# Two-branch attention layer with paged decode, gated merge and feed-forward

A Trainium2 kernel in Tile, and a series of changes to it. Each change is traced through the code, then its result is given.

The kernel runs one layer over 256 prompt tokens and 64 sample tokens: normalised projections, a softmax branch with block selection and a stick-breaking branch, sigmoid gates, an output projection and a feed-forward block. Weights are loaded, split into a high and a low part and multiplied in three matmuls each (two for the sample rows of `v`), accumulated in PSUM. Each `pair` handles two decode sequences in the generators `gen_scores`, `gen_soft` and `gen_values`, with cache pages gathered by indirect DMA, and `fill` puts steps of the prompt, projection and gate generators between their steps. The PE executes in the order in which the code writes its instructions, while the other engines may be reordered within their dependencies. Slots of tagged tiles in SBUF and in the eight PSUM banks are handed on when all accesses of the earlier tile are done.

## The inputs

The reference program's inputs, by name, type and shape:

~~~text
x_prompt: float32 [1, 256, 1024]
x_sample: float32 [8, 8, 1024]
cache_moba_k: float32 [1, 80, 128, 8, 64]
cache_moba_v: float32 [1, 80, 128, 8, 64]
cache_sb_k: float32 [1, 80, 128, 8, 64]
cache_sb_v: float32 [1, 80, 128, 8, 64]
page_table: int32 [8, 8]
g_mix: float32 [1, 1024]
w_in: float32 [1, 1024, 5120]
w_branch_moba: float32 [1, 512, 1024]
w_branch_sb: float32 [1, 512, 1024]
w_out: float32 [1, 1024, 1024]
g_ffn: float32 [1, 1024]
w_ffn_gate: float32 [1, 1024, 2816]
w_ffn_up: float32 [1, 1024, 2816]
w_ffn_down: float32 [1, 2816, 1024]
g_final: float32 [1024]
~~~

## The kernel

This version passes the check below.

~~~python
import numpy as np
import concourse.bass as bass
import concourse.tile as tile
from concourse import mybir
F32 = mybir.dt.float32
F32R = mybir.dt.float32r
I32 = mybir.dt.int32
AF = mybir.ActivationFunctionType
ALU = mybir.AluOpType
AX = mybir.AxisListType
PSUM = bass.MemoryType.PSUM
P = 128
D = 1024
KD = 8
NP_ = 256
NS = 64
T = NP_ + NS
DEC_B, DEC_S = 8, 8
H, HD = 8, 64
HP = H // 2
FF = 2816
KF = FF // P
N_PAGES, PAGE = 8, 128
PAST = N_PAGES * PAGE
OWN = DEC_S
NCOL = OWN + PAST
EPS = 1e-6
NEG = -1e30
SCALE = 0.125
SB, TB, OB, DB = 1, 2, 2, 2
RB = 6
ORDERED = {mybir.EngineType.PE}
WR, WB = 3, 3
FILL = (3.3, 6.6, 3.3, 3.3, 3.3)
def r32(ap):
    return ap.bitcast(F32)
class Net:
    def __init__(self, nc, tc, I, O):
        self.nc, self.tc, self.I, self.O = nc, tc, I, O
        self.n = 0
    def uid(self, s):
        self.n += 1
        return f"{s}_{self.n}"
    def split(self, hi, lo, raw):
        self.nc.scalar.activation(hi, raw, AF.Copy)
        self.nc.vector.tensor_tensor(lo, raw, r32(hi), ALU.subtract)
    def weights(self, src, shape):
        nc = self.nc
        raw = self.wpool.tile([P, 1024], F32, name=self.uid("wr"), tag="wr", bufs=WR)
        n = int(np.prod(shape))
        nc.sync.dma_start(raw[:, :n], src)
        hi = self.wpool.tile([P, 1024], F32R, name=self.uid("wh"), tag="wh", bufs=WB)
        lo = self.wpool.tile([P, 1024], F32R, name=self.uid("wl"), tag="wl", bufs=WB)
        self.split(hi[:, :n], lo[:, :n], raw[:, :n])
        if len(shape) == 2:
            return [t[:, :n].rearrange("p (a b) -> p a b", a=shape[0]) for t in (hi, lo)]
        return [t[:, :n].rearrange("p (a b c) -> p a b c", a=shape[0], b=shape[1]) for t in (hi, lo)]
    def acc(self, ps, pairs, first=True, last=True):
        nc = self.nc
        todo = []
        for (wh, wl), (xh, xl) in pairs:
            todo += [(wh, xh), (wh, xl), (wl, xh)]
        for i, (w, x) in enumerate(todo):
            nc.tensor.matmul(ps, w, x, start=first and i == 0, stop=last and i == len(todo) - 1)
    def dense_ps(self, cols=T):
        self.turn = not self.turn
        tag, bufs = ("t", TB) if self.wide and self.turn else ("d", DB)
        return self.pp.tile([P, cols], F32, name=self.uid("dps"), tag=tag, bufs=bufs)
    def constants(self):
        nc, I, c = self.nc, self.I, self.cpool
        self.idx_k = c.tile([P, DEC_B * N_PAGES], I32, name="idx_k")
        self.idx_v = c.tile([P, 2, DEC_B], I32, name="idx_v")
        pidx = c.tile([P, 2], I32, name="pidx")
        pt_k = c.tile([P, DEC_B * N_PAGES], I32, name="pt_k")
        pt_v = c.tile([P, DEC_B], I32, name="pt_v")
        pt = I["pt"]
        nc.sync.dma_start(pidx, I["c_pidx"])
        nc.sync.dma_start(pt_k, bass.AP(tensor=pt.tensor, offset=pt.offset, ap=[[0, P], [1, DEC_B * N_PAGES]]))
        nc.sync.dma_start(pt_v, bass.AP(tensor=I["ptT"].tensor, offset=I["ptT"].offset,
                                        ap=[[DEC_B, N_PAGES], [0, 16], [1, DEC_B]]))
        nc.vector.tensor_scalar(self.idx_k, pt_k, PAGE, None, op0=ALU.mult)
        nc.vector.tensor_tensor(self.idx_k, self.idx_k, pidx[:, 0:1].to_broadcast([P, DEC_B * N_PAGES]), ALU.add)
        for h in range(2):
            nc.vector.tensor_scalar(self.idx_v[:, h], pt_v, 32, h, op0=ALU.mult, op1=ALU.add)
            nc.vector.tensor_tensor(self.idx_v[:, h], self.idx_v[:, h], pidx[:, 1:2].to_broadcast([P, DEC_B]), ALU.add)
    def constants2(self):
        nc, I, c = self.nc, self.I, self.cpool
        self.ident = c.tile([P, P], F32, name="ident")
        self.ones = c.tile([P, P], F32, name="ones")
        self.cosr = c.tile([P, T], F32, name="cosr")
        self.sinr = c.tile([P, T], F32, name="sinr")
        self.rstd = c.tile([P, T], F32, name="rstd")
        self.rtok = c.tile([P, 4], F32, name="rtok")
        self.diag = c.tile([P, 2, P], F32, name="diag")
        self.small = c.tile([P, 24 + 2 * OWN + 4 + 1], F32, name="small")
        nc.sync.dma_start(self.small, I["c_small"])
        self.g_mix, self.g_ffn, self.g_fin = (self.small[:, 8 * i:8 * i + 8] for i in range(3))
        self.own_mask = [self.small[:, 24 + OWN * i:24 + OWN * (i + 1)] for i in range(2)]
        self.order = self.small[:, 24 + 2 * OWN:24 + 2 * OWN + 4]
        self.eps = self.small[:, 24 + 2 * OWN + 4:24 + 2 * OWN + 5]
        nc.vector.memset(self.ones, 1.0)
    def constants3(self):
        nc, I = self.nc, self.I
        nc.sync.dma_start(self.cosr, I["c_cos"])
        nc.sync.dma_start(self.sinr, I["c_sin"])
        nc.sync.dma_start(self.ident, I["c_ident"])
        nc.sync.dma_start(self.diag, I["c_diag"])
    def rms(self, sq, out):
        ps = self.dense_ps()
        for k in range(KD):
            self.nc.tensor.matmul(ps, self.ones, sq[:, k], start=k == 0, stop=k == KD - 1)
        self.rsqrt(ps, out)
    def add_square(self, acc, x, first):
        nc = self.nc
        if first:
            nc.scalar.activation(acc, x, AF.Square)
            return
        sq = self.stg.tile([P, T], F32, name=self.uid("sq"), tag="y", bufs=3)
        nc.scalar.activation(sq, x, AF.Square)
        nc.vector.tensor_add(acc, acc, sq)
    def col_sum(self, acc):
        ps = self.pp.tile([P, T], F32, name=self.uid("cs"), tag="o", bufs=OB)
        self.nc.tensor.matmul(ps, self.ones, acc, start=True, stop=True)
        return ps
    def rsqrt(self, ps, out):
        nc = self.nc
        v = self.stg.tile([P, T], F32, name=self.uid("ms"), tag="y", bufs=3)
        w = self.stg.tile([P, T], F32, name=self.uid("nw"), tag="y", bufs=3)
        nc.scalar.activation(out, ps, AF.Sqrt, bias=self.eps, scale=1.0 / D)
        nc.vector.tensor_scalar(v, ps, 1.0 / D, EPS, op0=ALU.mult, op1=ALU.add)
        nc.vector.reciprocal(out, out)
        nc.vector.tensor_mul(w, out, out)
        nc.vector.scalar_tensor_tensor(w, w, -0.5, v, op0=ALU.mult, op1=ALU.mult)
        nc.vector.scalar_tensor_tensor(out, w, 1.5, out, op0=ALU.add, op1=ALU.mult)
    def load_x(self):
        nc = self.nc
        xp = self.xpool
        self.xh = xp.tile([P, KD, T], F32R, name="xh")
        self.xl = xp.tile([P, KD, T], F32R, name="xl")
        self.xs = xp.tile([P, KD, P], F32R, name="xs")
        x = self.tmp0.tile([P, KD, T], F32, name="x0")
        sq = self.tmp0.tile([P, KD, T], F32, name="sq0")
        for g in range(4):
            s = slice(2 * g, 2 * g + 2)
            nc.sync.dma_start(x[:, s], self.I["x"][:, s])
        for k in range(KD):
            g = self.g_mix[:, k:k + 1]
            nc.scalar.activation(self.xh[:, k], x[:, k], AF.Copy, scale=g)
            nc.vector.scalar_tensor_tensor(self.xl[:, k], x[:, k], g, r32(self.xh[:, k]), op0=ALU.mult, op1=ALU.subtract)
        for k in range(KD):
            nc.gpsimd.tensor_tensor(sq[:, k], x[:, k], x[:, k], ALU.mult)
        nc.scalar.activation(self.xs[:, :, 0:NS], r32(self.xh[:, :, NP_:T]), AF.Copy)
        nc.vector.tensor_copy(self.xs[:, :, NS:P], r32(self.xl[:, :, NP_:T]))
        return sq
    def rstd_1(self, sq):
        nc = self.nc
        self.rms(sq, self.rstd)
        nc.vector.tensor_mul(self.cosr, self.cosr, self.rstd)
        nc.vector.tensor_mul(self.sinr, self.sinr, self.rstd)
    def rstd_tok(self):
        nc = self.nc
        ps = self.pp.tile([P, 512], F32, name=self.uid("tp"), tag="t", bufs=TB)
        for i in range(2):
            nc.tensor.transpose(ps[:, i * P:(i + 1) * P], self.rstd[:, i * P:(i + 1) * P], self.ident)
        nc.tensor.transpose(ps[:NS, 2 * P:3 * P], self.rstd[:, NP_:T], self.ident)
        nc.vector.tensor_copy(self.rtok[:, 0:2], ps[:, 0:2 * P:P])
        nc.vector.tensor_copy(self.rtok[0:NS, 2:3], ps[:NS, 2 * P:2 * P + 1])
        nc.scalar.activation(self.rtok[NS:P, 2:3], ps[:NS, 2 * P:2 * P + 1], AF.Copy)
    def project(self, f):
        w = self.weights(self.I["w_in"][f], (KD, P))
        ps = self.dense_ps()
        self.acc(ps, [((w[0][:, k], w[1][:, k]), (self.xh[:, k], self.xl[:, k])) for k in range(KD)])
        return ps
    def branch_tiles(self, br):
        t = {n: self.fpool.tile([P, HP, T], F32, name=f"{n}T{br}", tag="F5", bufs=6) for n in ("q", "k")}
        t["v"] = self.vpool.tile([P, 2, H * HD], F32, name=f"v{br}", tag="v", bufs=1)
        t["vs"] = self.vpool.tile([P, H * HD], F32, name=f"vs{br}")
        t["o"] = self.opool.tile([P, HP, T], F32, name=f"oT{br}")
        self.nc.gpsimd.memset(t["vs"][NS:], 0.0)
        return t
    def qk_tile(self, br, which, hp, ps):
        nc = self.nc
        y = self.B[br]["qk"[which]][:, hp]
        if br == 0:
            rot = self.stg.tile([P, T], F32, name=self.uid("rot"), tag="rot", bufs=2)
            for q in range(4):
                s = q ^ 1
                nc.scalar.activation(rot[32 * q:32 * q + 32], ps[32 * s:32 * s + 32], AF.Copy)
            nc.vector.tensor_mul(y, ps, self.cosr)
            nc.vector.tensor_mul(rot, rot, self.sinr)
            nc.vector.tensor_add(y, y, rot)
        else:
            nc.vector.tensor_mul(y, ps, self.rstd)
        if which:
            nc.sync.dma_start(self.O[f"k{br}"][hp], y)
    def gen_v_half(self, br, c):
        nc, t = self.nc, self.B[br]
        ws = [self.weights(self.I[f"w_v{br}"][c, kh], (4, 256)) for kh in range(2)]
        w = [(ws[k // 4][0][:, k % 4], ws[k // 4][1][:, k % 4]) for k in range(KD)]
        st = self.stg
        cs = slice(256 * c, 256 * c + 256)
        for i in range(2):
            ps = self.dense_ps(256)
            a = slice(i * P, i * P + P)
            self.acc(ps, [((self.xh[:, k, a], self.xl[:, k, a]), w[k]) for k in range(KD)])
            nc.scalar.activation(t["v"][:, i, cs], ps, AF.Copy, scale=self.rtok[:, i:i + 1])
            yield 2.6
        ps = self.dense_ps(256)
        for k in range(KD):
            for j in range(2):
                nc.tensor.matmul(ps, self.xs[:, k], w[k][j], start=k + j == 0, stop=k + j == KD)
        tmp = st.tile([NS, 256], F32, name=self.uid("vt"), tag="vt", bufs=1)
        nc.scalar.activation(tmp, ps[NS:P], AF.Copy, scale=self.rtok[NS:P, 2:3])
        nc.vector.scalar_tensor_tensor(t["vs"][:NS, cs], ps[:NS], self.rtok[:NS, 2:3], tmp, op0=ALU.mult, op1=ALU.add)
        if c:
            for i in range(2):
                nc.sync.dma_start(self.O[f"v{br}"][i * P:(i + 1) * P], t["v"][:, i])
            nc.sync.dma_start(self.O[f"v{br}"][NP_:], t["vs"][:NS])
        yield 1.8
    def gen_qk(self, br):
        self.B[br] = self.branch_tiles(br)
        for which, hp in [(w, h) for w in range(2) for h in range(HP)]:
            self.qk_tile(br, which, hp, self.project(8 * br + 4 * which + hp))
            yield 3.3
    def gen_v(self, br):
        for c in range(2):
            yield from self.gen_v_half(br, c)
    def gen_gate(self, br):
        for e in range(KD):
            n = 8 * br + e
            if n % HP == 0:
                self.gates.append(self.fpool.tile([P, HP, T], F32, name=f"gate{n // HP}", tag="F5", bufs=6))
            ps = self.project(16 + n)
            y = self.stg.tile([P, T], F32, name=self.uid("y"), tag="y", bufs=3)
            self.nc.vector.tensor_mul(y, ps, self.rstd)
            self.nc.scalar.activation(self.gates[n // HP][:, n % HP], y, AF.Sigmoid)
            yield 3.3
    def gen_prompt(self, br):
        nc, t, w = self.nc, self.B[br], self.work
        q, k = t["q"], t["k"]
        for u in range(2):
            a = []
            for half in range(2):
                n = NP_ - half * P
                S = [self.dense_ps(512) for e in range(2)]
                for i in range(2):
                    for e in range(2):
                        r = slice(HD * e, HD * e + HD)
                        nc.tensor.matmul(S[e][:, i * n:(i + 1) * n], q[r, 2 * u + i, half * P:half * P + P],
                                         k[r, 2 * u + i, half * P:NP_], start=True, stop=True)
                z = w.tile([P, 2, 2, n], F32, name=self.uid("z"), tag=f"pz{half}", bufs=1)
                Sv = [v[:, :2 * n].rearrange("p (i k) -> p i k", i=2) for v in S]
                dg = self.diag[:, br, None, :].to_broadcast([P, 2, P])
                for e in range(2):
                    nc.vector.tensor_tensor(z[:, e, :, 0:P], Sv[e][:, :, 0:P], dg, ALU.add)
                    if half == 0:
                        nc.scalar.activation(z[:, e, :, P:], Sv[e][:, :, P:], AF.Copy)
                zh = z.rearrange("p e i k -> p (e i) k")
                zf = z.rearrange("p e i k -> p (e i k)")
                yield 1.5
                if br == 0:
                    sm = w.tile([P, 16], F32, name=self.uid("sm"), tag="sm", bufs=2)
                    mx, sums, rs = sm[:, 0:4], sm[:, 4:8], sm[:, 8:12]
                    nc.vector.tensor_reduce(mx, zh, AX.X, ALU.max)
                    nc.vector.tensor_scalar(mx, mx, -SCALE, None, op0=ALU.mult)
                    for h in range(4):
                        nc.scalar.activation(zh[:, h], zh[:, h], AF.Exp, bias=mx[:, h:h + 1], scale=SCALE,
                                             accum_out=sums[:, h:h + 1])
                    nc.vector.reciprocal(rs, sums)
                    for h in range(4):
                        nc.vector.tensor_scalar(zh[:, h], zh[:, h], rs[:, h:h + 1], None, op0=ALU.mult)
                else:
                    s = w.tile([P, 4, n], F32, name=self.uid("s"), tag="s0", bufs=1)
                    kp = w.tile([P, 4, n], F32, name=self.uid("kp"), tag="s2", bufs=1)
                    nc.scalar.activation(kp.rearrange("p h k -> p (h k)"), zf, AF.Sigmoid, scale=-SCALE)
                    nc.scalar.activation(s.rearrange("p h k -> p (h k)"), zf, AF.Sigmoid, scale=SCALE)
                    nc.vector.memset(zh[:, :, 0:1], 1.0)
                    for h in range(4):
                        nc.vector.tensor_tensor_scan(zh[:, h, 1:], kp[:, h, :n - 1], self.zeros.to_broadcast([P, n - 1]),
                                                     initial=1.0, op0=ALU.mult, op1=ALU.add)
                    nc.vector.tensor_mul(zh, s, zh)
                a.append(zh)
            yield 0.5
            pt0 = w.tile([P, 4, P], F32, name=self.uid("pt"), tag="pta", bufs=1)
            pt1 = w.tile([P, 4, 2, P], F32, name=self.uid("pt"), tag="ptb", bufs=1)
            for g in range(3):
                tp = self.pp.tile([P, 512], F32, name=self.uid("tp"), tag="t", bufs=TB)
                for i in range(4):
                    if g == 2:
                        src = a[0][:, i, 0:P]
                    else:
                        h, half = 2 * g + i // 2, i % 2
                        src = a[half][:, h, (1 - half) * P:(2 - half) * P]
                    nc.tensor.transpose(tp[:, i * P:(i + 1) * P], src, self.ident)
                if g == 2:
                    nc.vector.tensor_copy(pt0.rearrange("p h k -> p (h k)"), tp)
                else:
                    nc.scalar.activation(pt1[:, 2 * g:2 * g + 2].rearrange("p h a k -> p (h a k)"), tp, AF.Copy)
            yield 1.5
            po = self.dense_ps(2 * NP_).rearrange("p (i q) -> p i q", i=2)
            for i in range(2):
                for kt in (1, 0):
                    for e in range(2):
                        h = 2 * e + i
                        r = slice(HD * e, HD * e + HD)
                        c0 = (2 * (2 * u + i) + e) * HD
                        mv = pt1[:, h].rearrange("p a k -> p (a k)") if kt else pt0[:, h]
                        nc.tensor.matmul(po[r, i, :NP_ if kt else P], t["v"][:, kt, c0:c0 + HD], mv,
                                         start=kt == 1, stop=kt == 0)
            nc.scalar.activation(t["o"][:, 2 * u:2 * u + 2, :NP_], po, AF.Copy)
            yield 1.5
    def load_k(self, br, b, half):
        raw = self.craw.tile([P, 4, 512], F32, name=self.uid("kr"), tag="cr", bufs=RB)
        for g in range(4):
            n = b * N_PAGES + half * 4 + g
            self.nc.gpsimd.indirect_dma_start(
                out=raw[:, g], out_offset=None, in_=self.I[f"ck{br}"],
                in_offset=bass.IndirectOffsetOnAxis(ap=self.idx_k[:, n:n + 1], axis=0))
        return raw
    def load_v(self, br, b, half):
        raw = self.craw.tile([P, 4, 512], F32, name=self.uid("vr"), tag="cr", bufs=RB)
        self.nc.gpsimd.indirect_dma_start(
            out=raw.rearrange("p a b -> p (a b)"), out_offset=None, in_=self.I[f"cv{br}"],
            in_offset=bass.IndirectOffsetOnAxis(ap=self.idx_v[:, half, b:b + 1], axis=0))
        return raw
    def gen_scores(self, br, u, box):
        nc, t = self.nc, self.B[br]
        QS = self.QS[u % 2]
        qbase = QS.rearrange("p a b -> p (a b)")
        for e in range(2):
            r = slice(HD * e, HD * e + HD)
            src = t["q"][r, :, NP_ + 16 * u:NP_ + 16 * u + 16].rearrange("p h (x q) -> p h x q", x=2)
            c = qbase[r, 8 * e:8 * e + 8]
            dst = bass.AP(tensor=c.tensor, offset=c.offset, ap=[list(c.ap[0]), [P + 16, HP], [64, 2], [1, 8]])
            if e:
                nc.scalar.activation(dst, src, AF.Copy)
            else:
                nc.vector.tensor_copy(dst, src)
        own = self.pp.tile([P, 512], F32, name=self.uid("own"), tag="t", bufs=TB)
        for hp in range(HP):
            nc.tensor.matmul(own[:, :16], QS[:, hp], t["k"][:, hp, NP_ + 16 * u:NP_ + 16 * u + 16],
                             start=hp == 0, stop=hp == HP - 1)
        zo = self.work.tile([P, OWN], F32, name=self.uid("zo"), tag="zo", bufs=2)
        for x in range(2):
            r = slice(64 * x, 64 * x + 64)
            nc.vector.tensor_tensor(zo[r], own[r, 8 * x:8 * x + 8], self.own_mask[br][r], ALU.add)
        S = self.pp.tile([P, 2, 512], F32, name=self.uid("S"), tag="s", bufs=SB)
        for half in range(2):
            raw = [self.load_k(br, 2 * u + x, half) for x in range(2)]
            for i in range(2):
                for y in range(4):
                    x, hp, r = y // 2, 2 * (y % 2) + i, slice(32 * y, 32 * y + 32)
                    nc.tensor.matmul(S[r, half], QS[:, hp, r], raw[x][:, :, hp * P:(hp + 1) * P], start=i == 0, stop=i == 1)
            yield 1.9
        box["S"], box["zo"] = S, zo
    def gen_soft(self, br, u, box):
        nc, w = self.nc, self.work
        S, zo = box["S"].rearrange("p a b -> p (a b)"), box["zo"]
        p = w.tile([P, 8, N_PAGES, 16], F32, name=self.uid("p"), tag="p", bufs=1)
        pown = w.tile([P, P], F32, name=self.uid("pown"), tag="pown", bufs=2)
        nc.gpsimd.memset(pown, 0.0)
        owns = [(slice(64 * x, 64 * x + 64), slice(16 * u + 8 * x, 16 * u + 8 * x + 8)) for x in range(2)]
        if br == 0:
            st = w.tile([P, 32], F32, name=self.uid("st"), tag="st", bufs=2)
            g, v1, v2, nb, m = st[:, 0:4], st[:, 4:5], st[:, 5:9], st[:, 9:14], st[:, 14:19]
            sums, rs = st[:, 19:24], st[:, 24:25]
            Sb = S.rearrange("p (b k) -> p b k", b=4)
            nc.vector.tensor_reduce(g, Sb, AX.X, ALU.add)
            nc.vector.tensor_reduce(m[:, 1:5], Sb, AX.X, ALU.max)
            nc.vector.tensor_reduce(m[:, 0:1], zo, AX.X, ALU.max)
            nc.vector.memset(nb[:, 0:1], 0.0)
            nc.vector.tensor_reduce(v1, g, AX.X, ALU.min)
            nc.vector.scalar_tensor_tensor(v2, g, v1, self.order, op0=ALU.is_equal, op1=ALU.mult)
            nc.vector.tensor_reduce(v1, v2, AX.X, ALU.max)
            nc.vector.tensor_scalar(nb[:, 1:5], v2, v1, NEG, op0=ALU.is_equal, op1=ALU.mult)
            nc.vector.tensor_tensor(m, m, nb, ALU.add)
            nc.vector.tensor_reduce(v1, m, AX.X, ALU.max)
            nc.vector.tensor_scalar(nb, nb, v1, SCALE, op0=ALU.subtract, op1=ALU.mult)
            for i in range(4):
                nc.scalar.activation(
                    p[:, :, 2 * i:2 * i + 2].rearrange("p j g q -> p g j q"),
                    Sb[:, i].rearrange("p (g j q) -> p g j q", g=2, j=8),
                    AF.Exp, bias=nb[:, 1 + i:2 + i], scale=SCALE, accum_out=sums[:, 1 + i:2 + i])
            for r, cs in owns:
                nc.scalar.activation(pown[r, cs], zo[r], AF.Exp, bias=nb[r, 0:1], scale=SCALE, accum_out=sums[r, 0:1])
            nc.vector.tensor_reduce(rs, sums, AX.X, ALU.add)
            nc.vector.reciprocal(rs, rs)
            box["rs"] = rs
        else:
            s = w.tile([P, NCOL], F32, name=self.uid("s"), tag="s0", bufs=1)
            kp = w.tile([P, NCOL], F32, name=self.uid("kp"), tag="s2", bufs=1)
            nc.vector.memset(kp[:, 0:1], 1.0)
            nc.scalar.activation(kp[:, 1:1 + OWN], zo, AF.Sigmoid, scale=-SCALE)
            nc.scalar.activation(kp[:, 1 + OWN:], S[:, :PAST - 1], AF.Sigmoid, scale=-SCALE)
            nc.vector.tensor_tensor_scan(kp[:, 1:], kp[:, 1:], self.zeros.to_broadcast([P, NCOL - 1]), initial=1.0,
                                         op0=ALU.mult, op1=ALU.add)
            nc.scalar.activation(s[:, :OWN], zo, AF.Sigmoid, scale=SCALE)
            nc.scalar.activation(s[:, OWN:], S, AF.Sigmoid, scale=SCALE)
            for j in range(2):
                a, d = (v[:, OWN:].rearrange("p (g j q) -> p j g q", g=N_PAGES, j=8)[:, 4 * j:4 * j + 4] for v in (s, kp))
                nc.vector.tensor_mul(p[:, 4 * j:4 * j + 4], a, d)
            for r, cs in owns:
                nc.vector.tensor_mul(pown[r, cs], s[r, :OWN], kp[r, :OWN])
        yield 0.0
        PT = []
        pf = p.rearrange("p j g q -> p j (g q)")
        for g in range(2):
            tp = self.pp.tile([P, 512], F32, name=self.uid("tp"), tag="t", bufs=TB)
            for i in range(4):
                nc.tensor.transpose(tp[:, i * P:(i + 1) * P], pf[:, 4 * g + i], self.ident)
            pt = w.tile([P, 4, P], F32, name=self.uid("pt"), tag=f"pt{g}", bufs=1)
            if g:
                nc.vector.tensor_copy(pt.rearrange("p j r -> p (j r)"), tp)
            else:
                nc.scalar.activation(pt.rearrange("p j r -> p (j r)"), tp, AF.Copy)
            PT += [pt[:, j] for j in range(4)]
        tp = self.pp.tile([P, 512], F32, name=self.uid("tp"), tag="t", bufs=TB)
        nc.tensor.transpose(tp[:, :P], pown, self.ident)
        pto = w.tile([P, P], F32, name=self.uid("pto"), tag="pto", bufs=1)
        nc.vector.tensor_copy(pto, tp[:, :P])
        box["PT"] = PT + [pto]
        yield 1.0
    def gen_values(self, br, u, box):
        nc, t, w = self.nc, self.B[br], self.work
        PT = box["PT"]
        po = self.pp.tile([P, 256], F32, name=self.uid("po"), tag="o", bufs=OB)
        for j in range(9):
            if j == 8:
                vs = [[t["vs"]] * 9] * 2
            elif j % 4 == 0:
                vs = [[], []]
                for x in range(2):
                    raw = self.load_v(br, 2 * u + x, j // 4)
                    vs[x] = [raw[:, i % 4] for i in range(8)]
            for y in range(4):
                x, c, r = y // 2, 256 * (y % 2), slice(32 * y, 32 * y + 32)
                nc.tensor.matmul(po[r], PT[j][:, r], vs[x][j][:, c:c + 256], start=j == 0, stop=j == 8)
            if j % 4 == 3:
                yield 2.2
        yield 0.5
        o = w.tile([P, 256], F32, name=self.uid("o"), tag="o", bufs=1)
        if br == 0:
            nc.scalar.activation(o, po, AF.Copy, scale=box["rs"])
        else:
            nc.scalar.activation(o, po, AF.Copy)
        tp = self.pp.tile([P, 512], F32, name=self.uid("tp"), tag="t", bufs=TB)
        for i in range(2):
            nc.tensor.transpose(tp[:, i * P:(i + 1) * P], o[:, i * P:(i + 1) * P], self.ident)
        for i in range(2):
            for e in range(2):
                r = slice(HD * e, HD * e + HD)
                src = tp[r, i * P:(i + 1) * P].rearrange("p (x g h q) -> p g x h q", x=2, g=2, h=4)[:, :, :, 2 * i + e]
                dst = t["o"][r, i::2, NP_ + 16 * u:NP_ + 16 * u + 16].rearrange("p g (x q) -> p g x q", x=2)
                if e:
                    nc.scalar.activation(dst, src, AF.Copy)
                else:
                    nc.vector.tensor_copy(dst, src)
        yield 0.3
    def merge_branches(self):
        nc, I = self.nc, self.I
        m, y = self.mpool, self.stg
        oh = [m.tile([P, HP, T], F32R, name=f"oh{b}") for b in range(2)]
        ol = [m.tile([P, HP, T], F32R, name=f"ol{b}") for b in range(2)]
        for b in range(2):
            for hp in range(HP):
                self.split(oh[b][:, hp], ol[b][:, hp], self.B[b]["o"][:, hp])
        mh = m.tile([P, KD, T], F32R, name="mh")
        ml = m.tile([P, KD, T], F32R, name="ml")
        for e2 in range(KD // 2):
            w = [self.weights(I[f"w_b{b}"][e2], (2, HP, P)) for b in range(2)]
            for e in range(2):
                n = 2 * e2 + e
                u = []
                for b in range(2):
                    ps = self.dense_ps()
                    self.acc(ps, [((w[b][0][:, e, k], w[b][1][:, e, k]), (oh[b][:, k], ol[b][:, k])) for k in range(HP)])
                    v = y.tile([P, T], F32, name=self.uid("y"), tag="y", bufs=3)
                    gi = 8 * b + n
                    nc.vector.tensor_mul(v, ps, self.gates[gi // HP][:, gi % HP])
                    u.append(v)
                nc.vector.tensor_add(u[0], u[0], u[1])
                self.split(mh[:, n], ml[:, n], u[0])
        return mh, ml
    def out_proj(self, mh, ml):
        nc, I = self.nc, self.I
        q, y = self.qpool, self.stg
        self.x1 = x1 = q.tile([P, KD, T], F32, name="x1")
        self.x1h = xh = q.tile([P, KD, T], F32R, name="x1h")
        self.x1l = xl = q.tile([P, KD, T], F32R, name="x1l")
        self.rstd2 = rstd = q.tile([P, T], F32, name="rstd2")
        nc.sync.dma_start(x1, I["x"])
        acc = q.tile([P, T], F32, name="acc1")
        for e in range(KD):
            w = self.weights(I["w_out"][e], (KD, P))
            ps = self.dense_ps()
            self.acc(ps, [((w[0][:, k], w[1][:, k]), (mh[:, k], ml[:, k])) for k in range(KD)])
            nc.vector.tensor_add(x1[:, e], ps, x1[:, e])
            g = self.g_ffn[:, e:e + 1]
            nc.scalar.activation(xh[:, e], x1[:, e], AF.Copy, scale=g)
            nc.vector.scalar_tensor_tensor(xl[:, e], x1[:, e], g, r32(xh[:, e]), op0=ALU.mult, op1=ALU.subtract)
            self.add_square(acc, x1[:, e], e == 0)
        self.rsqrt(self.col_sum(acc), rstd)
    def feed_forward(self):
        nc, I, y = self.nc, self.I, self.stg
        x1, xh, xl, rstd = self.x1, self.x1h, self.x1l, self.rstd2
        self.fh = self.ffpool.tile([P, KF, T], F32R, name="fh")
        self.fl = self.ffpool.tile([P, KF, T], F32R, name="fl")
        for f in range(KF):
            pss = []
            for i in range(2):
                w = self.weights(I["w_ff"][f, i], (KD, P))
                ps = self.dense_ps()
                self.acc(ps, [((w[0][:, k], w[1][:, k]), (xh[:, k], xl[:, k])) for k in range(KD)])
                pss.append(ps)
                if i == 0:
                    a = y.tile([P, T], F32, name=self.uid("a"), tag="y", bufs=3)
                    nc.vector.tensor_mul(a, ps, rstd)
                    s = y.tile([P, T], F32, name=self.uid("s"), tag="rot", bufs=2)
                    nc.scalar.activation(s, a, AF.Silu)
                    nc.vector.tensor_mul(s, s, rstd)
            v = y.tile([P, T], F32, name=self.uid("v"), tag="y", bufs=3)
            nc.vector.tensor_mul(v, pss[1], s)
            self.split(self.fh[:, f], self.fl[:, f], v)
        acc = self.qpool.tile([P, T], F32, name="acc2")
        for e in range(KD):
            ps = self.dense_ps()
            k0 = 0
            for kn in (8, 7, 7):
                w = self.weights(I["w_down"][e][:, k0:k0 + kn], (kn, P))
                self.acc(ps, [((w[0][:, k], w[1][:, k]), (self.fh[:, k0 + k], self.fl[:, k0 + k])) for k in range(kn)],
                         first=k0 == 0, last=k0 + kn == KF)
                k0 += kn
            nc.vector.tensor_add(x1[:, e], ps, x1[:, e])
            self.add_square(acc, x1[:, e], e == 0)
        self.rsqrt(self.col_sum(acc), rstd)
        for e in range(KD):
            nc.vector.scalar_tensor_tensor(x1[:, e], x1[:, e], self.g_fin[:, e:e + 1], rstd, op0=ALU.mult, op1=ALU.mult)
            if e % 2:
                nc.sync.dma_start(self.O["y"][:, e - 1:e + 1], x1[:, e - 1:e + 1])
    def build(self):
        from contextlib import ExitStack
        nc, tc = self.nc, self.tc
        self.B, self.gates, self.wide, self.turn = {}, [], False, False
        def drain(g):
            for _ in g:
                pass
        def fill(side, us):
            while us > 0:
                c = next(side, None)
                if c is None:
                    return
                us -= c
        def chain(*gs):
            for g in gs:
                yield from g
        def pair(br, u, side):
            box = {}
            scores, soft, values = (f(br, u, box) for f in (self.gen_scores, self.gen_soft, self.gen_values))
            next(scores)
            fill(side, FILL[0])
            drain(scores)
            next(soft)
            fill(side, FILL[1])
            drain(soft)
            next(values)
            fill(side, FILL[2])
            next(values)
            if u == 0:
                fill(side, FILL[3])
            next(values)
            fill(side, FILL[4])
            drain(values)
        with ExitStack() as top:
            pool = lambda n, **k: tc.tile_pool(name=n, bufs=1, **k)
            self.pp = top.enter_context(pool("pp", space=PSUM))
            self.cpool = top.enter_context(pool("cpool"))
            self.wpool = top.enter_context(pool("wpool"))
            self.stg = top.enter_context(pool("stg"))
            self.fpool = top.enter_context(pool("fpool"))
            self.opool = top.enter_context(pool("opool"))
            with ExitStack() as mid:
                self.xpool = mid.enter_context(pool("xpool"))
                self.vpool = mid.enter_context(pool("vpool"))
                self.craw = mid.enter_context(pool("craw"))
                self.constants2()
                with pool("tmp0") as self.tmp0:
                    sq = self.load_x()
                    self.constants()
                    self.constants3()
                    self.rstd_1(sq)
                self.work = mid.enter_context(pool("work"))
                self.QS = [self.work.tile([P, HP, P], F32, name=f"QS{i}") for i in range(2)]
                self.zeros = self.work.tile([P, 1], F32, name="zeros")
                for q in self.QS:
                    nc.gpsimd.memset(q, 0.0)
                nc.gpsimd.memset(self.zeros, 0.0)
                self.rstd_tok()
                drain(self.gen_qk(0))
                side = chain(self.gen_v(0), self.gen_prompt(0), self.gen_qk(1), self.gen_v(1))
                for u in range(4):
                    pair(0, u, side)
                drain(side)
                side = chain(self.gen_prompt(1), self.gen_gate(0), self.gen_gate(1))
                for u in range(4):
                    pair(1, u, side)
                drain(side)
            self.wide = True
            with pool("qpool") as self.qpool:
                with pool("mpool") as self.mpool:
                    self.out_proj(*self.merge_branches())
                with pool("ffpool") as self.ffpool:
                    self.feed_forward()
def layouts(i):
    a = {}
    f = lambda x: np.ascontiguousarray(x)
    xp, xs = np.asarray(i["x_prompt"]), np.asarray(i["x_sample"])
    x = np.concatenate([xp[0, ::-1], xs[:, ::-1].reshape(NS, D)])
    a["x"] = f(x.T.reshape(KD, P, T).transpose(1, 0, 2))
    def tiles(w, k, n):
        return f(np.asarray(w).reshape(k, P, n, P).transpose(2, 1, 0, 3))
    w = np.asarray(i["w_in"])[0]
    cols = lambda lo, hi: tiles(w[:, lo:hi], KD, (hi - lo) // P)
    a["w_in"] = np.concatenate([cols(0, 1024), cols(1536, 2560), cols(3072, 5120)])
    for b, lo in ((0, 1024), (1, 2560)):
        v = w[:, lo:lo + 512].reshape(2, 4, P, 2, 256)
        a[f"w_v{b}"] = f(v.transpose(3, 0, 2, 1, 4))
    for b, n in ((0, "w_branch_moba"), (1, "w_branch_sb")):
        v = np.asarray(i[n])[0].reshape(HP, P, 4, 2, P)
        a[f"w_b{b}"] = f(v.transpose(2, 1, 3, 0, 4))
    a["w_out"] = tiles(np.asarray(i["w_out"])[0], KD, KD)
    a["w_ff"] = f(np.stack([tiles(np.asarray(i[n])[0], KD, KF) for n in ("w_ffn_gate", "w_ffn_up")], 1))
    a["w_down"] = tiles(np.asarray(i["w_ffn_down"])[0], KF, KD)
    for b, n in ((0, "moba"), (1, "sb")):
        k = np.asarray(i[f"cache_{n}_k"])[0, :, ::-1]
        pool = k.shape[0]
        k = k.reshape(pool, PAGE, HP, P).transpose(0, 3, 2, 1)
        a[f"ck{b}"] = f(k).reshape(pool * P, HP * PAGE)
        v = np.asarray(i[f"cache_{n}_v"])[0, :, ::-1]
        v = v.reshape(pool, 8, 16, H * HD).transpose(0, 2, 1, 3)
        a[f"cv{b}"] = f(v).reshape(pool * 32, 4 * H * HD)
    pt = np.asarray(i["page_table"])[:, ::-1]
    a["pt"] = f(pt)
    a["ptT"] = f(pt.T)
    gains = [np.asarray(g).reshape(KD, P).T for g in (i["g_mix"][0], i["g_ffn"][0], i["g_final"])]
    p = np.arange(P)
    c = np.arange(OWN)
    q = p % OWN
    own = [np.where(c[None] >= q[:, None], 0.0, NEG), np.where(c[None] > q[:, None], 0.0, NEG)]
    order = np.broadcast_to(np.arange(4.0, 0.0, -1.0), (P, 4))
    eps = np.full((P, 1), EPS)
    a["c_small"] = f(np.concatenate([*gains, *[v.astype(np.float32) for v in (*own, order, eps)]], 1))
    a["c_pidx"] = np.stack([p, p % 16 * 2], 1).astype(np.int32)
    a["c_ident"] = np.eye(P, dtype=np.float32)
    a["c_diag"] = np.stack([np.where(p[None] >= p[:, None], 0.0, NEG), np.where(p[None] > p[:, None], 0.0, NEG)], 1).astype(np.float32)
    pos = np.concatenate([np.arange(NP_ - 1, -1, -1), np.tile(PAST + np.arange(DEC_S - 1, -1, -1), DEC_B)]).astype(np.float32)
    half = HD // 2
    inv = (10000.0 ** (-np.arange(half, dtype=np.float64) / half)).astype(np.float32)
    ang = (pos[:, None] * inv[None]).astype(np.float32)
    j = p % half
    sign = np.where(p % HD < half, -1.0, 1.0).astype(np.float32)
    a["c_cos"] = f(np.cos(ang).T[j])
    a["c_sin"] = f(np.sin(ang).T[j] * sign[:, None])
    return a
OUTS = {
    "y": (P, KD, T),
    "k0": (HP, P, T), "v0": (T, H * HD), "k1": (HP, P, T), "v1": (T, H * HD),
}
def program(arrays):
    import concourse.bacc as bacc
    nc = bacc.Bacc("TRN2", target_bir_lowering=False, num_devices=1)
    I = {n: nc.dram_tensor(f"in_{n}", v.shape, mybir.dt.from_np(v.dtype), kind="ExternalInput").ap() for n, v in arrays.items()}
    O = {n: nc.dram_tensor(f"out_{n}", s, F32, kind="ExternalOutput").ap() for n, s in OUTS.items()}
    with tile.TileContext(nc, schedule_with_timeline_sim=True) as tc:
        with tc.manual_schedule(engines=ORDERED):
            Net(nc, tc, I, O).build()
    return nc
def kernel(**inputs):
    from concourse.bass_utils import run_bass_kernel_spmd as run
    arrays = layouts(inputs)
    nc = program(arrays)
    r = run(nc, [{f"in_{n}": v for n, v in arrays.items()}], core_ids=[0]).results[0]
    y = np.asarray(r["out_y"]).transpose(1, 0, 2).reshape(D, T).T
    y_p = np.ascontiguousarray(y[:NP_][::-1]).reshape(1, NP_, D)
    y_s = np.ascontiguousarray(y[NP_:].reshape(DEC_B, DEC_S, D)[:, ::-1])
    rows_p, rows_s = [], []
    for n in ("k0", "v0", "k1", "v1"):
        v = np.asarray(r[f"out_{n}"])
        if n[0] == "k":
            v = v.reshape(H * HD, T).T
        rows_p.append(np.ascontiguousarray(v[:NP_][::-1]).reshape(1, 1, NP_, H, HD))
        rows_s.append(np.ascontiguousarray(v[NP_:].reshape(DEC_B, DEC_S, H * HD)[:, ::-1]).reshape(1, DEC_B, DEC_S, H, HD))
    return (y_p, y_s, *rows_p, *rows_s)
~~~

## The check

Each version is built for the chip and then run in the instruction-level simulator with its race detector on. The run must end, and the outputs must be finite and agree with the reference within bounds. A version can fail by a data race (a PSUM bank conflict among them), a semaphore race, a deadlock, NaN or inf, wrong values, a read of memory that it has not written, or a refusal by the build. The simulator fills memory that was never written with NaN and refuses most reads of bytes that still belong to an earlier tile. Tile gives a tile its slot at its first write; tiles of one tag take their slots in the order in which the code first writes them, while other ready work may be reordered; a deadlock over slots is found when the kernel is built.

## Change 1, to the kernel above

~~~diff
--- before.py
+++ after.py
@@ -269,8 +269,9 @@
                     nc.vector.reciprocal(rs, sums)
                     for h in range(4):
                         nc.vector.tensor_scalar(zh[:, h], zh[:, h], rs[:, h:h + 1], None, op0=ALU.mult)
+                    a.append(zh)
                 else:
-                    s = w.tile([P, 4, n], F32, name=self.uid("s"), tag="s0", bufs=1)
+                    s = w.tile([P, 4, n], F32, name=self.uid("s"), tag=f"s{half}", bufs=1)
                     kp = w.tile([P, 4, n], F32, name=self.uid("kp"), tag="s2", bufs=1)
                     nc.scalar.activation(kp.rearrange("p h k -> p (h k)"), zf, AF.Sigmoid, scale=-SCALE)
                     nc.scalar.activation(s.rearrange("p h k -> p (h k)"), zf, AF.Sigmoid, scale=SCALE)
~~~

In `gen_prompt`, an `a.append(zh)` is added at the end of the `br == 0` path, and the tile `s` of the other path takes the tag `f"s{half}"` instead of `"s0"`. Two things are to be checked: whether `a[half]` in the transposes names the `zh` of that half for both values of `br`, and whether the slots of `s0` and `s1` fit beside the other tiles of `work`.

The added `a.append(zh)` stands in the `br == 0` arm of the loop over `half`, and the `a.append(zh)` that follows the whole `if`/`else` is not in the diff and stays. For `br == 1` the list gets one entry per half. For `br == 0` each half appends twice, so `a` holds the half-0 `zh` at indices 0 and 1 and the half-1 `zh` at 2 and 3.

In `src = a[half][:, h, (1 - half) * P:(2 - half) * P]` the case `half == 1` takes columns 0 to 127 of `a[1]`. The half-0 `zh` has 256 columns, so the slice is legal. `pt1[:, h, 1]` then carries the weights of queries 0–127 for keys 0–127, and the matmul applies them to `t["v"][:, 1]`, keys 128–255, for queries 128–255.

The tags of `work` sum to 35872 bytes per partition, and `s1` adds 4 × 128 × 4 = 2048. The other open pools leave about 38 KiB, so the slots fit. The prompt's softmax branch is wrong for half its queries.

Verdict: it gives wrong values.

Result: the version gave wrong values.

~~~text
output 0 (1, 256, 1024): relative error 6.659e-01 (under 2e-2 is asked for); farthest at (0, 67, 491): 3.286064386367798 for -9.685847282409668
output 1 (8, 8, 1024): relative error 1.750e-06 (under 2e-2 is asked for); farthest at (3, 7, 433): 3.3275325298309326 for 3.3275609016418457
output 2 (1, 1, 256, 8, 64): relative error 4.441e-07 (under 2e-2 is asked for); farthest at (0, 0, 99, 2, 62): -8.157757759094238 for -8.157748222351074
output 3 (1, 1, 256, 8, 64): relative error 4.380e-07 (under 2e-2 is asked for); farthest at (0, 0, 36, 5, 12): -7.535260200500488 for -7.535270690917969
output 4 (1, 1, 256, 8, 64): relative error 4.412e-07 (under 2e-2 is asked for); farthest at (0, 0, 26, 3, 30): -9.059356689453125 for -9.059366226196289
[cut]
~~~

## Change 2, to the kernel above

~~~diff
--- before.py
+++ after.py
@@ -389,18 +389,19 @@
         else:
             s = w.tile([P, NCOL], F32, name=self.uid("s"), tag="s0", bufs=1)
             kp = w.tile([P, NCOL], F32, name=self.uid("kp"), tag="s2", bufs=1)
-            nc.vector.memset(kp[:, 0:1], 1.0)
-            nc.scalar.activation(kp[:, 1:1 + OWN], zo, AF.Sigmoid, scale=-SCALE)
-            nc.scalar.activation(kp[:, 1 + OWN:], S[:, :PAST - 1], AF.Sigmoid, scale=-SCALE)
-            nc.vector.tensor_tensor_scan(kp[:, 1:], kp[:, 1:], self.zeros.to_broadcast([P, NCOL - 1]), initial=1.0,
-                                         op0=ALU.mult, op1=ALU.add)
+            z = w.tile([P, NCOL], F32, name=self.uid("z"), tag="z", bufs=1)
+            nc.scalar.activation(kp[:, :OWN], zo, AF.Sigmoid, scale=-SCALE)
+            nc.scalar.activation(kp[:, OWN:], S, AF.Sigmoid, scale=-SCALE)
             nc.scalar.activation(s[:, :OWN], zo, AF.Sigmoid, scale=SCALE)
             nc.scalar.activation(s[:, OWN:], S, AF.Sigmoid, scale=SCALE)
+            nc.vector.memset(z[:, 0:1], 1.0)
+            nc.vector.tensor_tensor_scan(z[:, 1:], kp[:, :NCOL - 1], self.zeros.to_broadcast([P, NCOL - 1]), initial=1.0,
+                                         op0=ALU.mult, op1=ALU.add)
             for j in range(2):
-                a, d = (v[:, OWN:].rearrange("p (g j q) -> p j g q", g=N_PAGES, j=8)[:, 4 * j:4 * j + 4] for v in (s, kp))
+                a, d = (v[:, OWN:].rearrange("p (g j q) -> p j g q", g=N_PAGES, j=8)[:, 4 * j:4 * j + 4] for v in (s, z))
                 nc.vector.tensor_mul(p[:, 4 * j:4 * j + 4], a, d)
             for r, cs in owns:
-                nc.vector.tensor_mul(pown[r, cs], s[r, :OWN], kp[r, :OWN])
+                nc.vector.tensor_mul(pown[r, cs], s[r, :OWN], z[r, :OWN])
         yield 0.0
         PT = []
         pf = p.rearrange("p j g q -> p j (g q)")
~~~

In `gen_soft` for `br == 1`, `kp` now holds the unshifted sigmoids, and the scan writes its running product to a new tile `z` of tag `"z"`, which the products with `s` read. Two things are to be checked: whether each column of `z` holds the product of exactly the `kp` columns before it, and whether SBUF has room for the slot of `z` in `work`.

`kp[:, :OWN]` takes the sigmoids of `zo` and `kp[:, OWN:]` those of `S`, 8 + 1024 = `NCOL` = 1032 columns. `z[:, 0:1]` is 1.0. The scan starts from `initial=1.0`, multiplies by `kp[:, :NCOL - 1]` and writes `z[:, 1:]`, so column c of `z` is the product of `kp` columns 0 to c − 1, as the products with `s` require.

The tag `"z"` is new, so `work` gains a slot of 1032 × 4 = 4128 bytes per partition. Its other tags sum to 35872: the two `QS` 4096, `pz0` and `pz1` 6144, `s0` and `s2` 8256, `pta` and `ptb` 6144, `p` 4096, `pt0` and `pt1` 4096, small tiles 3040. The total becomes 40000.

The Trainium skill's SBUF page gives 224 KiB less 16 KiB of descriptor scratch, 212992 bytes. Open around `work` are `craw` 49152, `wpool` 36864, `fpool` 30720, `xpool` 24576, `opool` 10240, `vpool` 8192, `stg` 7424 and `cpool` 6752. About 39072 bytes are left, and `work` cannot be placed.

Verdict: the build refuses it.

Result: the version was refused by the build.

~~~text
ValueError: Not enough space for pool "work" with 39.0625 kb per partition, max_allocated=0 in MemoryType.SB. There was 38 kb per partition left
  Pool allocated at kernel.py:592
  line 681, in kernel: nc = program(arrays)
  line 676, in program: Net(nc, tc, I, O).build()
  line 574, in build: with ExitStack() as top:
~~~

## Change 3, to the kernel above

~~~diff
--- before.py
+++ after.py
@@ -31,9 +31,29 @@
 RB = 6
 ORDERED = {mybir.EngineType.PE}
 WR, WB = 3, 3
-FILL = (3.3, 6.6, 3.3, 3.3, 3.3)
+SLACK, P0_US, WEIGHTS_US, SOFT_US = 1.0, 45.0, 1.45, (7.0, 6.0)
 def r32(ap):
     return ap.bitcast(F32)
+class Plan:
+    TILE_US = 2.95
+    def __init__(self):
+        self.now, self.dma = 0.0, 12.0
+        self.there, self.freed = [], []
+        self.taken = 0
+    def run(self, us, dma=0.0):
+        self.now += us
+        self.dma += dma
+    def tiles(self, n):
+        while len(self.there) < self.taken + n:
+            i = len(self.there) - RB
+            if i >= 0:
+                self.dma = max(self.dma, self.freed[i])
+            self.dma += self.TILE_US
+            self.there.append(self.dma)
+        return self.there[self.taken + n - 1]
+    def release(self, n):
+        self.taken += n
+        self.freed += [self.now] * n
 class Net:
     def __init__(self, nc, tc, I, O):
         self.nc, self.tc, self.I, self.O = nc, tc, I, O
@@ -544,32 +564,48 @@
         def drain(g):
             for _ in g:
                 pass
-        def fill(side, us):
-            while us > 0:
-                c = next(side, None)
-                if c is None:
-                    return
-                us -= c
-        def chain(*gs):
-            for g in gs:
-                yield from g
-        def pair(br, u, side):
+        plan = Plan()
+        units = []
+        def side_step():
+            while units:
+                c = next(units[0][1], None)
+                if c is not None:
+                    plan.run(c, WEIGHTS_US * (units[0][0] != "prompt"))
+                    return True
+                units.pop(0)
+            return False
+        def finish(name):
+            while any(n == name for n, _ in units):
+                side_step()
+        def until(ready):
+            while plan.now < ready - SLACK and side_step():
+                pass
+            plan.now = max(plan.now, ready)
+        def pair(br, u):
             box = {}
             scores, soft, values = (f(br, u, box) for f in (self.gen_scores, self.gen_soft, self.gen_values))
-            next(scores)
-            fill(side, FILL[0])
+            for half in range(2):
+                until(plan.tiles(2))
+                next(scores)
+                plan.run(1.9 if half else 2.7)
+                plan.release(2)
             drain(scores)
             next(soft)
-            fill(side, FILL[1])
+            until(plan.now + SOFT_US[br])
             drain(soft)
+            plan.run(1.0)
+            for half in range(2):
+                until(max(plan.tiles(2), plan.now + 0.8 * (half == 0)))
+                next(values)
+                plan.run(2.1)
+                plan.release(2)
+            if u == 0:
+                finish(f"v{br}")
             next(values)
-            fill(side, FILL[2])
-            next(values)
-            if u == 0:
-                fill(side, FILL[3])
-            next(values)
-            fill(side, FILL[4])
+            plan.run(0.5)
+            until(plan.now + 1.0)
             drain(values)
+            plan.run(0.2)
         with ExitStack() as top:
             pool = lambda n, **k: tc.tile_pool(name=n, bufs=1, **k)
             self.pp = top.enter_context(pool("pp", space=PSUM))
@@ -596,14 +632,17 @@
                 nc.gpsimd.memset(self.zeros, 0.0)
                 self.rstd_tok()
                 drain(self.gen_qk(0))
-                side = chain(self.gen_v(0), self.gen_prompt(0), self.gen_qk(1), self.gen_v(1))
+                plan.now = P0_US
+                units += [("v0", self.gen_v(0)), ("qk1", self.gen_qk(1)), ("prompt", self.gen_prompt(0)),
+                          ("v1", self.gen_v(1)), ("prompt", self.gen_prompt(1)), ("gate0", self.gen_gate(0))]
                 for u in range(4):
-                    pair(0, u, side)
-                drain(side)
-                side = chain(self.gen_prompt(1), self.gen_gate(0), self.gen_gate(1))
+                    pair(0, u)
+                finish("qk1")
+                units.append(("gate1", self.gen_gate(1)))
                 for u in range(4):
-                    pair(1, u, side)
-                drain(side)
+                    pair(1, u)
+                while side_step():
+                    pass
             self.wide = True
             with pool("qpool") as self.qpool:
                 with pool("mpool") as self.mpool:
~~~

The fixed `FILL` budgets give way to a `Plan` timing model that decides when side work from the list `units` runs, and the side generators are reordered. Two things are to be checked: whether every `F5` and `v` tile that reuses a slot comes after the last reads of the slot's earlier tile, and whether `finish` completes each branch's `gen_qk` and `gen_v` before `pair` reads their tiles.

`F5` has six slots. `gen_qk(0)`, drained first, fills two with branch 0's `q` and `k`, `gen_qk(1)` two more, and `gen_gate(0)` the last two. `gate2` and `gate3` come from `gen_gate(1)`, which joins `units` only after the four `pair(0, u)` calls. `side_step` advances only `units[0]`, so `gen_prompt(0)` is exhausted before `gen_gate(1)` starts, and every read of branch 0's `q` and `k` is written earlier. Tag `v` has one slot. Branch 1's `v` is first written in `gen_v(1)`, which stands behind `gen_prompt(0)`, the last reader of branch 0's `v`.

`finish(name)` steps the list until that unit is popped. `finish("qk1")` precedes `pair(1, 0)`. `gen_values` yields after `j` = 3 and 7, and at `u == 0` the call `finish(f"v{br}")` stands before the third `next(values)`, where `j == 8` reads `t["vs"]`. Each `v` unit also precedes its branch's `prompt` unit.

`Plan` only chooses how many side steps run in each gap. The closing `while side_step()` completes all gates before the merge.

Verdict: it passes the check.

Result: the version passed the check.

## Change 4, on top of change 3

~~~diff
--- before.py
+++ after.py
@@ -34,6 +34,7 @@
 SLACK, P0_US, WEIGHTS_US, SOFT_US = 1.0, 45.0, 1.45, (7.0, 6.0)
 def r32(ap):
     return ap.bitcast(F32)
+LOG = []
 class Plan:
     TILE_US = 2.95
     def __init__(self):
@@ -41,6 +42,7 @@
         self.there, self.freed = [], []
         self.taken = 0
     def run(self, us, dma=0.0):
+        LOG.append((self.now, us))
         self.now += us
         self.dma += dma
     def tiles(self, n):
@@ -64,11 +66,13 @@
     def split(self, hi, lo, raw):
         self.nc.scalar.activation(hi, raw, AF.Copy)
         self.nc.vector.tensor_tensor(lo, raw, r32(hi), ALU.subtract)
+    def load_weights(self, src, n):
+        raw = self.wpool.tile([P, 1024], F32, name=self.uid("wr"), tag="wr", bufs=WR)
+        self.nc.sync.dma_start(raw[:, :n], src)
+        return raw
     def weights(self, src, shape):
-        nc = self.nc
-        raw = self.wpool.tile([P, 1024], F32, name=self.uid("wr"), tag="wr", bufs=WR)
         n = int(np.prod(shape))
-        nc.sync.dma_start(raw[:, :n], src)
+        raw = self.early.pop(0) if self.early else self.load_weights(src, n)
         hi = self.wpool.tile([P, 1024], F32R, name=self.uid("wh"), tag="wh", bufs=WB)
         lo = self.wpool.tile([P, 1024], F32R, name=self.uid("wl"), tag="wl", bufs=WB)
         self.split(hi[:, :n], lo[:, :n], raw[:, :n])
@@ -163,6 +167,8 @@
         for g in range(4):
             s = slice(2 * g, 2 * g + 2)
             nc.sync.dma_start(x[:, s], self.I["x"][:, s])
+            if g % 2:
+                self.early.append(self.load_weights(self.I["w_in"][g // 2], KD * P))
         for k in range(KD):
             g = self.g_mix[:, k:k + 1]
             nc.scalar.activation(self.xh[:, k], x[:, k], AF.Copy, scale=g)
@@ -172,9 +178,8 @@
         nc.scalar.activation(self.xs[:, :, 0:NS], r32(self.xh[:, :, NP_:T]), AF.Copy)
         nc.vector.tensor_copy(self.xs[:, :, NS:P], r32(self.xl[:, :, NP_:T]))
         return sq
-    def rstd_1(self, sq):
+    def turn_rstd(self):
         nc = self.nc
-        self.rms(sq, self.rstd)
         nc.vector.tensor_mul(self.cosr, self.cosr, self.rstd)
         nc.vector.tensor_mul(self.sinr, self.sinr, self.rstd)
     def rstd_tok(self):
@@ -560,6 +565,7 @@
     def build(self):
         from contextlib import ExitStack
         nc, tc = self.nc, self.tc
+        self.early = []
         self.B, self.gates, self.wide, self.turn = {}, [], False, False
         def drain(g):
             for _ in g:
@@ -623,15 +629,21 @@
                     sq = self.load_x()
                     self.constants()
                     self.constants3()
-                    self.rstd_1(sq)
+                    self.rms(sq, self.rstd)
+                    self.turn_rstd()
                 self.work = mid.enter_context(pool("work"))
                 self.QS = [self.work.tile([P, HP, P], F32, name=f"QS{i}") for i in range(2)]
                 self.zeros = self.work.tile([P, 1], F32, name="zeros")
                 for q in self.QS:
                     nc.gpsimd.memset(q, 0.0)
                 nc.gpsimd.memset(self.zeros, 0.0)
+                self.wide = True
+                first = self.gen_qk(0)
+                for _ in range(3):
+                    next(first)
                 self.rstd_tok()
-                drain(self.gen_qk(0))
+                drain(first)
+                self.wide = False
                 plan.now = P0_US
                 units += [("v0", self.gen_v(0)), ("qk1", self.gen_qk(1)), ("prompt", self.gen_prompt(0)),
                           ("v1", self.gen_v(1)), ("prompt", self.gen_prompt(1)), ("gate0", self.gen_gate(0))]
~~~

Two `w_in` loads are issued inside `load_x` and queued in `early`, `gen_qk(0)` runs with `wide` set and with `rstd_tok` after its third step, and a `LOG` list is kept. Two things are to be checked: whether `weights` pops each `early` tile for the projection whose weights it holds, and whether `dense_ps` and `rstd_tok` can share the `t` slots in the fixed PE order.

`load_x` appends to `early` after `g` = 1 and `g` = 3, so the list holds `w_in[0]`, then `w_in[1]`, and `weights` pops from the front. Nothing between `load_x` and `gen_qk(0)` calls `weights`; `rms` multiplies by `self.ones`. The first two (`which`, `hp`) are (0, 0) and (0, 1), hence `project(0)` and `project(1)`, and each meets its own 1024 columns. The pair holds two of the three `wr` slots, and the third takes `w_in[2]`.

`rms` flips `turn` once, so under `wide` the eight projections use `d`, `t`, `d`, `t` and so on, with `rstd_tok` taking a `t` slot between the third and the fourth. Each tag has two slots. A later tile waits for the scalar and vector reads of an earlier one: those of `qk_tile` for a projection, the copies to `rtok` for the transposes. Together these reads and the transposes need `cosr`, `sinr` and `rstd`, which depend on the matmuls of `rms`, first in PE order. Every wait thus points backwards. `wide` is cleared before the pairs, and `LOG` emits nothing.

Verdict: it passes the check.

Result: the version passed the check.

## Change 5, to the kernel above

~~~diff
--- before.py
+++ after.py
@@ -239,7 +239,7 @@
         nc, t, w = self.nc, self.B[br], self.work
         q, k = t["q"], t["k"]
         for u in range(2):
-            a = []
+            a, sums = [], []
             for half in range(2):
                 n = NP_ - half * P
                 S = [self.dense_ps(512) for e in range(2)]
@@ -248,7 +248,7 @@
                         r = slice(HD * e, HD * e + HD)
                         nc.tensor.matmul(S[e][:, i * n:(i + 1) * n], q[r, 2 * u + i, half * P:half * P + P],
                                          k[r, 2 * u + i, half * P:NP_], start=True, stop=True)
-                z = w.tile([P, 2, 2, n], F32, name=self.uid("z"), tag=f"pz{half}", bufs=1)
+                z = w.tile([P, 2, 2, n], F32, name=self.uid("z"), tag=f"z{half}", bufs=1)
                 Sv = [v[:, :2 * n].rearrange("p (i k) -> p i k", i=2) for v in S]
                 dg = self.diag[:, br, None, :].to_broadcast([P, 2, P])
                 for e in range(2):
@@ -269,8 +269,9 @@
                     nc.vector.reciprocal(rs, sums)
                     for h in range(4):
                         nc.vector.tensor_scalar(zh[:, h], zh[:, h], rs[:, h:h + 1], None, op0=ALU.mult)
+                    a.append(zh)
                 else:
-                    s = w.tile([P, 4, n], F32, name=self.uid("s"), tag="s0", bufs=1)
+                    s = w.tile([P, 4, n], F32, name=self.uid("s"), tag=f"s{half}", bufs=1)
                     kp = w.tile([P, 4, n], F32, name=self.uid("kp"), tag="s2", bufs=1)
                     nc.scalar.activation(kp.rearrange("p h k -> p (h k)"), zf, AF.Sigmoid, scale=-SCALE)
                     nc.scalar.activation(s.rearrange("p h k -> p (h k)"), zf, AF.Sigmoid, scale=SCALE)
@@ -278,11 +279,11 @@
                     for h in range(4):
                         nc.vector.tensor_tensor_scan(zh[:, h, 1:], kp[:, h, :n - 1], self.zeros.to_broadcast([P, n - 1]),
                                                      initial=1.0, op0=ALU.mult, op1=ALU.add)
-                    nc.vector.tensor_mul(zh, s, zh)
-                a.append(zh)
+                    nc.vector.tensor_mul(s, s, zh)
+                    a.append(s)
             yield 0.5
             pt0 = w.tile([P, 4, P], F32, name=self.uid("pt"), tag="pta", bufs=1)
-            pt1 = w.tile([P, 4, 2, P], F32, name=self.uid("pt"), tag="ptb", bufs=1)
+            pt1 = w.tile([P, 4, 2, P], F32, name=self.uid("pt"), tag="p", bufs=1)
             for g in range(3):
                 tp = self.pp.tile([P, 512], F32, name=self.uid("tp"), tag="t", bufs=TB)
                 for i in range(4):
~~~

In `gen_prompt`, tiles are retagged (`z{half}`, `s{half}`, and `"p"` for `pt1`), the `br == 1` product goes to `s`, each path appends its own result, and `sums` starts as a list. Two things are to be checked: whether `pt1` and `gen_soft`'s `p` can share one slot under the PE order, and whether `s0` can be freed before `gen_soft` needs it.

In `pair(1, 0)` the first `fill` of 3.3 takes the steps of 1.5, 1.5 and 0.5 of `gen_prompt(1)`, so `s` of both halves is kept in `a`. `next(soft)` then brings `gen_soft`'s code for `s` and `p`, and the `fill` of 6.6 starts with the prompt's transposes and `pt1`. `p` and `pt1` share the single slot of tag `"p"`, and `p` stands first, so `pt1` must wait until `p` is written and released.

`s0` has one slot too. `gen_soft`'s `s` waits for the prompt's half-0 `s`, whose last reads are the transposes of `g == 2`. These need a third tile of tag `t`, but `TB` is 2, and the tiles of `g` = 0 and 1 hold both until `AF.Copy` moves them into `pt1`. `pt1` waits for `p`, `p` is a product of `gen_soft`'s `s`, and that `s` waits for `s0`: the circle closes.

Tag `"p"` has a circle of its own, since `p`'s transposes lie behind `g == 2` on the PE. It is not reached, because `p` is never written.

Verdict: it deadlocks.

Result: the version deadlocked.

~~~text
DeadlockException: Deadlock detected!
Tile pown_370_2869 (needed by I-2870, InstMemset from kernel.py::362) is waiting for a slot of tag 'pown' of pool 'work' (bufs=2); all of that tag's slots are held by pown_255_2112, pown_321_2523.
Tile wh_314_2456 (needed by I-2458, InstActivation from kernel.py::45) is waiting for a slot of tag 'wh' of pool 'wpool' (bufs=3); all of that tag's slots are held by wh_290_2272, wh_297_2330, wh_302_2368.
Tile wr_343_2649 (needed by I-2650, InstDMACopy from kernel.py::51) is waiting for a slot of tag 'wr' of pool 'wpool' (bufs=3); all of that tag's slots are held by wr_313_2454, wr_324_2538, wr_329_2572.
Tile s_256_2114 (needed by I-2120, InstActivation from kernel.py::398) is waiting for a slot of tag 's0' of pool 'work' (bufs=1); all of that tag's slots are held by s_245_2048.
[cut]
~~~
